# A change to a kernel

A Trainium2 kernel in raw Bass. Each change is traced through the code before it is run; then its result is given, and at the end why.

## The inputs

From the reference program:

~~~python
D_MODEL = 1024
BATCH = 1
SEQ = 1024
DEPTH = 2
DEC_BATCH = 8
DEC_SEQ = 8
PAST_LEN = 4096
PAGE_SIZE = 128
HEAD_DIM = 64
NSA_HEADS = 12
NSA_KV_HEADS = 2
NSA_GROUP = NSA_HEADS // NSA_KV_HEADS
NSA_WIDTH = NSA_HEADS * HEAD_DIM
NSA_KV_WIDTH = NSA_KV_HEADS * HEAD_DIM
CMP_BLOCK = 64
CMP_HIDDEN = 128
SLC_BLOCK = CMP_BLOCK
SLC_TOPN = 16
WINDOW = 512
Q_CHUNK = 64
FORCED_SCORE = 1e4
XATTN_HEADS = 4
XATTN_WIDTH = XATTN_HEADS * HEAD_DIM
N_MEM = 256
POOL_WINDOWS = (2, 4, 8, 16)
POOL_GROUPS = len(POOL_WINDOWS)
POOL_GROUP_DIM = 192
POOL_WIDTH = POOL_GROUPS * POOL_GROUP_DIM
POOL_STATE = max(POOL_WINDOWS) - 1
MIX_WIDTH = NSA_WIDTH + XATTN_WIDTH
NSA_IN_WIDTH = NSA_WIDTH + 6 * NSA_KV_WIDTH + 3 * NSA_HEADS + XATTN_WIDTH
POOL_IN_WIDTH = POOL_WIDTH + XATTN_WIDTH
D_FF = 2816
CONV_WIDTH = 3
REL_BUCKETS = 32
REL_MAX_DIST = 128
N_NSA_LAYERS = (DEPTH + 1) // 2
N_POOL_LAYERS = DEPTH // 2
EPS = 1e-6
NEG_INF = -1e30
kernel_name = 'nsa_pool_hybrid_decode_step'
~~~

The reference program's inputs, by name, type and shape:

~~~text
x_prompt: float32 [1, 1024, 1024]
x_sample: float32 [8, 8, 1024]
cache_nsa_kv: float32 [1, 320, 128, 4, 2, 64]
cache_nsa_win: float32 [1, 8, 512, 2, 2, 64]
cache_mem_kv: float32 [2, 8, 256, 2, 4, 64]
state_pool: float32 [1, 8, 15, 768]
state_ffn_conv: float32 [2, 8, 2, 5632]
page_table: int32 [8, 32]
mem_prompt: float32 [1, 256, 1024]
rel_bias: float32 [32, 12]
g_mix: float32 [2, 1024]
g_mem: float32 [2, 1024]
g_ffn: float32 [2, 1024]
w_in_nsa: float32 [1, 1024, 1828]
q_gain_nsa: float32 [1, 64]
k_gain_nsa: float32 [1, 64]
cmp_pos: float32 [1, 2, 64, 64]
cmp_w1: float32 [1, 2, 64, 64, 128]
cmp_b1: float32 [1, 2, 128]
cmp_w2: float32 [1, 2, 128, 64]
cmp_b2: float32 [1, 2, 64]
w_in_pool: float32 [1, 1024, 1024]
w_pool_grp: float32 [1, 4, 192, 192]
pool_scale: float32 [1, 768]
w_mem_kv: float32 [2, 1024, 512]
xq_gain: float32 [2, 64]
xk_gain: float32 [2, 64]
w_out: float32 [2, 1024, 1024]
w_up: float32 [2, 1024, 5632]
conv_w: float32 [2, 3, 5632]
conv_b: float32 [2, 5632]
w_down: float32 [2, 2816, 1024]
~~~

## The kernel

This version passes the check below. Parts that the changes do not touch are left out, as marked.

~~~python
from contextlib import ExitStack
import math
import numpy as np
import concourse.bass as bass
from concourse import mybir
F32 = mybir.dt.float32
F32R = mybir.dt.float32r
I32 = mybir.dt.int32
ALU = mybir.AluOpType
ACT = mybir.ActivationFunctionType
X = mybir.AxisListType.X
P = 128
# ... lines 13 to 24 left out
G, R = 2, 6
# ... lines 26 to 82 left out
        self.made, self.at = 0, {}
# ... lines 84 to 88 left out
        self.at[t.name] = self.nc.sbuf_base - 4 * math.prod(shape[1:])
# ... lines 90 to 183 left out
        for done, cols, src, after in ((self.tail_rooted, slice(SEQ, T), self.tail(), self.tail_summed),
                                       (self.rooted, slice(0, SEQ), self.body(), self.summed)):
# ... lines 186 to 279 left out
        only = only or range(len(terms))
# ... lines 281 to 300 left out
def project(k, name, w, w_src, n, terms, make_tokens, read, following=(), late_load=None, next_w=None):
    cols = len(terms) * P
    with ExitStack() as ctx:
        taken = k.sem(ctx, name + "_taken")
# ... lines 305 to 333 left out
        def _(pe):
# ... lines 335 to 337 left out
            def multiply(m, j, s):
                ready = (lambda i: tokens.wait_chunk(pe, i)) if isinstance(m, int) and m == 0 else None
                pe.wait_ge(taken, m + 1)
# ... lines 341 to 346 left out
        def _(dve):
            dve.sem_inc(taken, 2)
# ... lines 349 to 351 left out
            def take(m, j, s):
                w.wait_product(dve, m)
                read(dve, m, s).then_inc(taken, 1)
# ... lines 355 to 358 left out
def first_stage(k, ctx, w, x, x_loaded, parts, z, gain):
# ... lines 360 to 409 left out
    taken = k.sem(ctx, "w_in0_taken")
# ... lines 411 to 466 left out
    def _(pe):
# ... lines 468 to 506 left out
        def multiply(m, j, s):
            ready = (lambda i: tokens.wait_chunk(pe, i)) if isinstance(m, int) and m == 0 else None
            pe.wait_ge(taken, m + 1)
# ... lines 510 to 513 left out
        def sums():
            pe.wait_ge(taken, 3)
# ... lines 516 to 565 left out
    def _(dve):
# ... lines 567 to 589 left out
        dve.sem_inc(taken, 2)
# ... lines 591 to 611 left out
        def take(m, j, s):
# ... lines 613 to 618 left out
            last.then_inc(taken, 1)
# ... lines 620 to 847 left out
                m, a, cols = units[u]
                dve.wait_ge(spread, u + 1)
                dve.scalar_tensor_tensor(out=z[:, m, a:a + cols], in0=z[:, m, a:a + cols], scalar=c["gains"][:, m:m + 1],
                                         in1=k.ps[:, 4 + u % 3, 0:cols], op0=ALU.mult, op1=ALU.mult).then_inc(normed, 1)
            def finish(b):
                n = NCS if b < B else NCP
                dve.wait_ge(mapped, b + 1)
                dve.tensor_scalar(kc[:, key_cols(b)], mapped_keys(b, n), c["cmp_b2k"][:, 0:1], None, ALU.add)
                dve.tensor_tensor(comp_v[0:n, b, :], mapped_values(b, n), c["cmp_b2v"][0:n, :], ALU.add).then_inc(finished, 1)
            for b in range(1, B):
                if b < 3:
                    for u in range((b - 1) * SPREAD_IN, b * SPREAD_IN):
                        scale(u)
                elif b < 3 + 2 * G:
                    kv, g = (b - 3) // G, (b - 3) % G
                    ov = rows[1][:, PAGES:PAGES + OWN, :].rearrange("p a (k l g c) -> p k g l a c", k=2, l=L2, g=G)[:, kv, g, :, :, :]
                    dve.wait_ge(own_moved, b - 2)
                    dve.tensor_copy(ov, k.ps[:, 7, :].rearrange("p (a c l) -> p l a c", l=L2, c=2)).then_inc(own_written, 1)
                finish(b - 1)
            def copy_values(i):
                dve.wait_ge(hidden, B)
                dve.wait_ge(values_turned, i + 1)
                dve.tensor_copy(k.vals[:, i // 2, 4 * (i % 2):4 * (i % 2) + 4, :],
                                k.ps[:, 6 + i % 2, :].rearrange("p (t n) -> p t n", t=4)).then_inc(values_copied, 1)
            copy_values(0)
            copy_values(1)
            finish(B - 1)
            finish(B)
            dve.drain()
            dve.tensor_tensor(sq[:, :], kc[:, :], kc[:, :], ALU.mult).then_inc(squared, 1)
            copy_values(2)
            copy_values(3)
            dve.wait_ge(rooted, 1)
            dve.reciprocal(rms[:, :], rms[:, :])
            dve.drain()
            for b in (slice(0, B), slice(B, B + 1)):
                n = NCS if b.start == 0 else NCP
                at = slice(0, B * NCS) if b.start == 0 else key_cols(B)
                dve.scalar_tensor_tensor(out=comp_k[:, b, 0:n], in0=kc[:, at].rearrange("p (b n) -> p b n", n=n), scalar=c["gains"][:, Z_KS:Z_KS + 1],
                                         in1=rms[:, at].rearrange("p (b n) -> p b n", n=n), op0=ALU.mult, op1=ALU.mult)
        @block.scalar
        def _(act):
            def load_half(b, a=PAGES // 2, e=PAGES):
                load_some_pages(k, act, mybir.EngineType.Activation, b, a, e, k.ins["cmp_pages"], rows[b % 2], rows_loaded[b % 2])
            for m in range(NORMED):
                if m >= 2:
                    act.wait_ge(head_summed, m - 1)
                act.activation(head_sq[:, m % 2, :], z[:, m, :], ACT.Square).then_inc(head_squared, 1)
                if m == 1:
                    act.wait_ge(clamped, 1)
                if 1 <= m <= 8:
                    at = PAGES // 2 + (m - 1) % 4 * 4
                    load_half((m - 1) // 4, at, at + 4)
            act.wait_ge(head_summed, NORMED)
            act.activation(in_cuts(head_rstd), head_sums, ACT.Sqrt, bias=c["head_bias"][:, 0:1], scale=c["head_scale"][:, 0:1]).then_inc(head_rooted, 1)
            act.activation(z[:, Z_GATE, :], z[:, Z_GATE, :], ACT.Sigmoid).then_inc(gates_on, 1)
            act.wait_ge(head_inverted, 1)
            act.activation(rstd_parts[:, 0, :], head_rstd, ACT.Copy).then_inc(head_rounded, 1)
            act.wait_ge(bias_ready, 1)
            for b in range(B):
                cols = QP if b < B - 1 else WIDE
                act.wait_ge(hidden, b + 1)
                if b >= 2:
                    act.wait_ge(mapped, b - 1)
                for kv in range(2):
                    last = act.activation(hid[:, b % 2, kv, 0:cols].rearrange("p (g a c) -> p a g c", g=G, c=2),
                                          hidden_bank(b, kv, cols).rearrange("p (a g c) -> p a g c", g=G, c=2), ACT.Gelu_apprx_tanh, bias=bias[:, kv:kv + 1])
                last.then_inc(active, 1)
                if b + 2 < B:
                    load_half(b + 2)
            act.wait_ge(summed, 1)
            act.activation(rms[:, :], key_sums, ACT.Sqrt, bias=c["norm_bias"][:, Z_KS:Z_KS + 1],
                           scale=c["norm_scale"][:, Z_KS:Z_KS + 1]).then_inc(rooted, 1)
def prompt_attention(k, z, gates, area, comp_k, comp_v, mix):
    nc, c = k.nc, k.cst
    WK = WINDOW + P
    CUTW = 3 * P
    NEAR = 2 * P
    SMALL = 4 * P
    RING = 3
# ... lines 928 to 933 stand in the diff
        sel_small = k.sb(ctx, "logits_selected_small", [P, RING, G, SMALL])
        win_small = k.sb(ctx, "logits_window_small", [P, RING, G, SMALL])
        sel_large = k.sb(ctx, "logits_selected_large", [P, RING - 1, G, SEQ])
        win_large = k.sb(ctx, "logits_window_large", [P, RING - 1, G, WK])
        lc = k.sb(ctx, "logits_blocks", [P, 2 * RING, G, NCP])
        mx = k.sb(ctx, "maxima", [P, 2 * RING, G * 3, 3])
        nmx = k.sb(ctx, "negated_maxima", [P, 2 * RING, G * 3])
        sums = k.sb(ctx, "sums", [P, 2 * RING, G * 3])
        coef = k.sb(ctx, "coefficients", [P, 2 * RING, G * 3])
        pt = k.sb(ctx, "probs_turned", [P, 4, 512])
        third = z[:, Z_KC:Z_GATE, :].rearrange("p a n -> p (a n)")
        third_sel = third[:, 0:G * SEQ].rearrange("p (g n) -> p g n", g=G)
        third_win = third[:, G * SEQ:G * (SEQ + WK)].rearrange("p (g n) -> p g n", g=G)
        rows_stored = k.sem(ctx, "rows_stored")
        stored = k.sem(ctx, "windows_stored")
        tails_loaded = k.sem(ctx, "bias_tails_loaded")
        scored = k.sem(ctx, "scored")
        taken = k.sem(ctx, "scores_taken")
        biased = k.sem(ctx, "biased")
        exped = k.sem(ctx, "exped")
        scaled = k.sem(ctx, "probs_scaled")
        turned = k.sem(ctx, "turned")
        copied = k.sem(ctx, "turned_copied")
        valued = k.sem(ctx, "valued")
        placed = k.sem(ctx, "outputs_placed")
        block = ctx.enter_context(nc.Block())
        def slot(u):
            return u // 2 % RING * 2 + u % 2
        def selected(u):
            s = u // 2 % RING
            if u % 2 == 0:
                return sel_small[:, s, :, :]
            return sel_large[:, s, :, :] if s < RING - 1 else third_sel
        def window(u):
            s = u // 2 % RING
            if u % 2 == 0:
                return win_small[:, s, :, :]
            return win_large[:, s, :, :] if s < RING - 1 else third_win
        def widths(u):
            w = (units[u][1] + 1) * P
            return w, w if u % 2 == 0 else WK
        def group_list(u):
            t = units[u][1]
            first = 0 if u % 2 == 0 else t - 4
            every = [("s", y * P, y) for y in range(t + 1)]
            every += [("w", (y - first) * P, y) for y in range(first, t + 1)]
            every += [("c", 0, 0)]
            return [(u, every[y:y + 2]) for y in range(0, len(every), 2)]
        groups, ends = [], []
        for u in range(UN):
            groups += group_list(u)
            ends.append(len(groups))
        NGR = len(groups)
        NB = -(-NGR // 2)
        places = {}
        starts = [0] + [2 * ((ends[2 * p + 1] - 1) // 2) - 1 for p in range(NP)]
        for p in range(NP - 2):
# ... lines 991 to 1003 stand in the diff
            for q in range(L):
                sp.dma_start(k.row_tail[q:ROWS:L, :], k.row_dram[0, :, P - 1 - q:P - 1 - q + TAIL]).then_inc(tails_loaded, 16)
                sp.dma_start(k.row_far[q:ROWS:L, :], k.row_dram[0, :, 0:2]).then_inc(tails_loaded, 16)
            for dst, src in ((k.outs["win_k"][:, :, 0:WINDOW - L], k.ins["win_k"][:, :, L:WINDOW]),
                             (k.outs["win_v"][:, 0:WINDOW - L, :], k.ins["win_v"][:, L:WINDOW, :])):
                sp.dma_start(dst, src).then_inc(stored, 16)
            sp.wait_ge(stored, 2 * 16)
        @block.gpsimd
        def _(pool):
            pool.memset(mix[:, :, TE:T], 0.0)
        @block.tensor
        def _(pe):
# ... lines 1016 to 1023 stand in the diff
                t, keys = ((large, [(Z_KW, first, first + CUTW)]), (small, [(Z_KS, 0, (small + 1) * P)]),
                           (small, [(Z_KW, 0, (small + 1) * P)]), (large, [(Z_KS, 0, wl - 512)]),
                           (large, [(Z_KS, wl - 512, wl)]), (large, [(Z_KW, first + CUTW, first + WK)]))[f]
                for tile, a, e in keys:
                    for g in range(G):
                        d = group_rows(g)
                        last = pe.matmul(bank(at, g)[:, 0:e - a], z[d, i, t * P:(t + 1) * P], z[d, tile, a:e], start=True, stop=True)
                if f in (0, 5):
                    n, t = (CUTW, small) if f == 0 else (WK - CUTW, large)
                    for g in range(G):
                        d = group_rows(g)
                        last = pe.matmul(bank(at, g)[:, n:n + NCP], z[d, i, t * P:(t + 1) * P], comp_k[d, B, 0:NCP], start=True, stop=True)
                last.then_inc(scored, 1)
            def turn(a):
                if a >= NGR:
                    return
                u, group = groups[a]
                if a == 0 or groups[a - 1][0] != u:
                    pe.wait_ge(scaled, u + 1)
                if a >= 3:
                    pe.wait_ge(copied, a - 2)
                for y, (what, col, _) in enumerate(group):
                    src, w = {"s": (selected(u), P), "w": (window(u), P), "c": (lc[:, slot(u), :, :], NCP)}[what]
                    for g in range(G):
                        at_col = (2 * y + g) * P
                        last = pe.transpose(turned_bank(a)[0:w, at_col:at_col + P], src[:, g, col:col + w], c["ident"][:, :])
                last.then_inc(turned, 1)
            def values(a):
                if a >= NGR:
                    return
                u, group = groups[a]
                pe.wait_ge(copied, a + 1)
                first = a == 0 or groups[a - 1][0] != u
                if first and u >= 2:
                    pe.wait_ge(placed, u - 1)
                for y, (what, _, tile) in enumerate(group):
                    for g in range(G):
                        d = group_rows(g)
                        w, v = {"s": (P, k.vals[:, 0, tile, d]), "w": (P, k.vals[:, 1, tile, d]), "c": (NCP, comp_v[0:NCP, B, d])}[what]
                        last = pe.matmul(out(u)[d, :], v, pt[0:w, a % 4, (2 * y + g) * P:(2 * y + g + 1) * P],
                                         start=first and y == 0, stop=what == "c")
                if group[-1][0] == "c":
                    last.then_inc(valued, 1)
            for p in range(2):
                for f in range(PHASES):
                    score(p, f)
            for j in range(-1, NB):
                if j >= 0:
                    for p, f in places.get(2 * j, ()):
                        score(p, f)
                turn(2 * j + 2)
                turn(2 * j + 3)
                if j >= 0:
                    for p, f in places.get(2 * j + 1, ()):
                        score(p, f)
                    values(2 * j)
                    values(2 * j + 1)
        @block.vector
        def _(dve):
            dve.memset(mx[:], LOWEST)
            dve.drain()
            def near(h):
                return k.near_bias[:, h, :]
            def far(h, n):
                return k.near_bias[:, h, 0:1].broadcast_to([P, n])
            def take(dst, src, bias, u, which, x):
                return dve.tensor_tensor_reduce(dst, src, bias, 1.0, LOWEST, ALU.add, ALU.max, mx[:, slot(u), which, x:x + 1])
            def causal(u, at, dst, g, branch):
                w = widths(u)[0]
                n = min(w, NEAR)
                h = units[u][0] + g * R
                last = take(dst[:, g, w - n:w], bank(at, g)[:, w - n:w], near(h)[:, NEAR - n:NEAR], u, g * 3 + branch, 0)
                if w > n:
                    last = take(dst[:, g, 0:w - n], bank(at, g)[:, 0:w - n], far(h, w - n), u, g * 3 + branch, 1)
                return last
            def blocks(u, at, g, col):
                i, t = units[u]
                return take(lc[:, slot(u), g, :], bank(at, g)[:, col:col + NCP], k.block_bias[:, i + g * R, 16 - 2 * t:32 - 2 * t], u, g * 3 + 2, 0)
            def lower(u):
                s = slot(u)
                dve.drain()
                dve.tensor_reduce(nmx[:, s, :], mx[:, s, :, :], X, ALU.max)
                dve.drain()
                dve.tensor_scalar(nmx[:, s, :], nmx[:, s, :], -1.0, None, ALU.mult)
                dve.drain()
                dve.tensor_tensor(lc[:, s, :, :], lc[:, s, :, :], nmx[:, s, 2:6:3].rearrange("p (g o) -> p g o", o=1).broadcast_to([P, G, NCP]),
                                  ALU.add).then_inc(biased, 1)
            def phase(p, f):
                at = p * PHASES + f
                small, large = 2 * p, 2 * p + 1
                i = PERIODS[p][0]
                wl = widths(large)[0]
                dve.wait_ge(scored, at + 1)
                if f == 0:
                    if p == 2:
                        dve.wait_ge(rows_stored, 16)
                    if units[small][1] < 2:
                        dve.memset(mx[:, slot(small), :, 1], LOWEST)
                        dve.drain()
                for g in range(G):
                    h = i + g * R
                    b = bank(at, g)
                    if f == 0:
                        take(window(large)[:, g, 0:P], b[:, 0:P], k.edge_bias[:, h, :], large, g * 3 + 1, 0)
# ... lines 1128 to 1141 left out
                    last.then_inc(taken, 1)
# ... lines 1143 to 1192 left out
        def _(act):
# ... lines 1194 to 1212 left out
            def copy(a):
# ... lines 1214 to 1219 left out
                last.then_inc(copied, 1)
# ... lines 1221 to 1267 left out
def sample_attention(k, octx, zs, comp_k, comp_v, mix, past, spare, past_spare, first, following):
# ... lines 1269 to 1281 left out
    with ExitStack() as ctx:
# ... lines 1283 to 1336 left out
        taken = k.sem(ctx, "scores_taken")
# ... lines 1338 to 1343 left out
        copied = [k.sem(ctx, f"turned_copied{x}") for x in range(2)]
# ... lines 1345 to 1372 left out
        def _(pe):
# ... lines 1374 to 1409 left out
            def score(b, u):
                s = b % BUFFERS
                at = b * NS + u
                if at >= 3:
                    pe.wait_ge(taken, at - 2)
# ... lines 1415 to 1418 left out
            def turn(b, n):
# ... lines 1420 to 1424 left out
                pe.wait_ge(copied[at % 2], at // 2) if at >= 2 else None
# ... lines 1426 to 1429 left out
            def values(b, n):
# ... lines 1431 to 1434 left out
                pe.wait_ge(copied[at % 2], at // 2 + 1)
# ... lines 1436 to 1473 left out
        def copy(eng, b, n):
# ... lines 1475 to 1483 left out
            last.then_inc(copied[at % 2], 1)
# ... lines 1485 to 1526 left out
        def _(dve):
# ... lines 1528 to 1585 left out
            def take(b, u):
# ... lines 1587 to 1589 left out
                if u == 0:
                    dve.tensor_tensor_reduce(lw[0:ROWS, b % 2, 0:WINDOW], bank, k.row_window[:, 0:WINDOW], 1.0, LOWEST, ALU.add, ALU.max,
                                             lw[0:ROWS, b % 2, WIN:WIN + 1]).then_inc(taken, 1)
# ... lines 1593 to 1604 left out
                last.then_inc(taken, 1)
# ... lines 1606 to 1861 left out
def pooled_input(k, w, w_src, x, x_saved, mix, xn, following):
# ... lines 1863 to 1872 left out
    with ExitStack() as ctx:
# ... lines 1874 to 1882 left out
        at = [0]
# ... lines 1884 to 1902 left out
        taken = k.sem(ctx, "banks_taken")
# ... lines 1904 to 1966 left out
        def _(pe):
            w.start_pe(pe)
            def tile(t):
                if t >= 2:
                    pe.wait_ge(taken, t - 1)
                w.multiply(pe, t, t % 2, terms, cut_set(k, t % 2), (lambda i: tokens.wait_chunk(pe, i)) if t == 0 else None)
            def group(n):
# ... lines 1974 to 1976 left out
                if n < 2:
                    pe.wait_ge(taken, NTILES - 1 + n)
# ... lines 1979 to 2002 left out
            pe.wait_ge(taken, 1)
# ... lines 2004 to 2025 left out
        def _(dve):
# ... lines 2027 to 2034 left out
            def take(n):
# ... lines 2036 to 2039 left out
                last.then_inc(taken, 1)
# ... lines 2041 to 2070 left out
            for n in range(2):
# ... lines 2072 to 2074 left out
                last.then_inc(taken, 1)
# ... lines 2076 to 2081 left out
            def query(m):
# ... lines 2083 to 2085 left out
                last.then_inc(taken, 1)
# ... lines 2087 to 2107 left out
        def _(act):
# ... lines 2109 to 2118 left out
            def square(m, sq):
                act.wait_ge(taken, NPC + m + 1)
# ... lines 2121 to 2153 left out
def conv_ffn(k, layer, w, xn, x, following=(), result=None, saved=None):
# ... lines 2155 to 2163 left out
    with ExitStack() as ctx:
# ... lines 2165 to 2172 left out
        taken = k.sem(ctx, "banks_taken")
# ... lines 2174 to 2201 left out
        def _(sp):
# ... lines 2203 to 2216 left out
            if result is not None:
                for m in range(KC):
                    sp.wait_ge(taken, ALL - KC + m + 3)
# ... lines 2220 to 2235 left out
        def _(pe):
            w.start_pe(pe)
            def up_step(p, m, base):
                for av in range(2):
                    t = m * 2 + (base + av)
                    pe.wait_ge(taken, t + 1)
                    ready = (lambda i: norm.wait_chunk(pe, i)) if isinstance(t, int) and t == 0 else None
                    w.multiply(pe, t, av, [(P, h, l) for h, l in up], cut_set(k, av), ready)
            def down_step(p, m, n):
                pe.wait_ge(finished, starts[p] + n + 1)
                for s in range(2):
                    t = m * 2 + (down_base(p) + s)
                    pe.wait_ge(taken, t + 1)
                    w.multiply(pe, t, s, [(P, gh[:, i, :], gl[:, i, :]) for i in range(n)], cut_set(k, s))
            def sums():
                pe.wait_ge(taken, 3)
                norm.pe(pe)
            def last_down(p, n):
                for only in (range(0, n - 1), range(n - 1, n)):
                    pe.wait_ge(finished, starts[p] + only[-1] + 2)
                    for s in range(2):
                        t = down_base(p) + s
                        pe.wait_ge(taken, t + 1)
# ... lines 2259 to 2284 left out
        def _(dve):
            dve.sem_inc(taken, 2)
# ... lines 2287 to 2298 left out
            def first_products():
                for av in range(2):
# ... lines 2301 to 2303 left out
                    last.then_inc(taken, 1)
# ... lines 2305 to 2309 left out
            def convolve(p, m, base):
# ... lines 2311 to 2313 left out
                for av in range(2):
                    ep, es = ext_parts(av)
                    ch = m + (starts[p] + av * FC)
                    if not first:
# ... lines 2318 to 2320 left out
                        last.then_inc(taken, 1)
# ... lines 2322 to 2347 left out
            for p, n in enumerate(PARTS):
# ... lines 2349 to 2353 left out
                with dve.Fori(0, KC // 2) as m:
                    for s in range(2):
# ... lines 2356 to 2358 left out
                        last.then_inc(taken, 1)
# ... lines 2360 to 2388 left out
        k.ps = ctx.enter_context(nc.psum_tensor("banks", [P, 8, 512], F32))
# ... lines 2390 to 2468 left out
    at = np.concatenate([g * PG + np.arange(P) for g in groups] + [g * PG + np.arange(P, PG) for g in groups])
# ... lines 2470 to 2603 left out
    at = {s: c - Z_KS for s, c in enumerate((Z_KC, Z_VC, Z_KS, Z_VS, Z_KW, Z_VW))}
# ... lines 2605 to 2619 left out
~~~

## The check

Each version is built for the chip and then run in the instruction-level simulator with its race detector on. The run must end, and the outputs must be finite and agree with the reference within bounds. A version can fail by a data race, a semaphore race, a deadlock, NaN or inf, wrong values, a read of memory that it has not written, or a refusal by the build. The simulator fills memory that was never written with NaN and refuses most reads of bytes that still belong to an earlier tile.

## Change 1, to the kernel above

~~~diff
--- before.py
+++ after.py
@@ -928,6 +928,7 @@
     PERIODS = [(i, x) for i in range(R) for x in range(QT // 2)]
     NP = len(PERIODS)
     PHASES = 6
+    SB = 4
     units = [(i, t) for i, x in PERIODS for t in (x, QT - 1 - x)]
     UN = len(units)
     with ExitStack() as ctx:
@@ -991,13 +992,13 @@
             for f in range(PHASES):
                 places.setdefault(starts[p] + f * (starts[p + 1] - starts[p]) // PHASES, []).append((p + 2, f))
         def bank(f, g):
-            return k.ps[:, (G * f + g) % 3, :]
+            return k.ps[:, (G * f + g) % SB, :]
         def group_rows(g):
             return slice(g * HD, (g + 1) * HD)
         def out(u):
-            return k.ps[:, 6 + u % 2, 0:P]
+            return k.ps[:, 7, u % 2 * P:(u % 2 + 1) * P]
         def turned_bank(a):
-            return k.ps[:, 3 + a % 3, :]
+            return k.ps[:, SB + a % 3, :]
         @block.sync
         def _(sp):
             sp.dma_start(k.outs["rows"], z[:, Z_KS:Z_GATE, :]).then_inc(rows_stored, 16)
@@ -1016,8 +1017,8 @@
             def score(p, f):
                 i, x = PERIODS[p]
                 at = p * PHASES + f
-                if at >= 1:
-                    pe.wait_ge(taken, G * at - 1)
+                if at >= SB // G:
+                    pe.wait_ge(taken, G * (at - SB // G + 1))
                 small, large = x, QT - 1 - x
                 wl = (large + 1) * P
                 first = (large - 4) * P
~~~

### Trace

1. The hunks in order.
   - Hunk 1 adds `SB = 4`.
   - Hunk 2 moves `bank(f, g)` from PSUM banks 0..2 to 0..3. It moves `out(u)` from a bank per parity (6 or 7) to two 128-column halves of bank 7. It moves `turned_bank(a)` from banks 3..5 to 4..6.
   - Hunk 3 changes the guard of `score` from `at >= 1`, `G * at - 1` to `at >= 2`, `G * (at - 1)` on `taken`.

2. Score ring. With G = 2, phase `at` uses indices 2at and 2at+1 mod 4: at=0 uses banks 0,1; at=1 uses 2,3; at=2 uses 0,1 again. Do the waits cover reuse? The old formula fixes the count: in a ring of 3, index 2at+1 reuses the bank of index 2at-2, whose take is number 2at-1, which is `G * at - 1`. So `taken` rises once per phase and g. Now at=2 waits for 2, meaning phase 0 has been taken; at=3 waits for 4. The last phase is at = 24*6-1 = 143: it waits for 284, and phases 0..141 give 284. Both banks are free each time. The `last.then_inc(taken, 1)` line is printed, although its surroundings are left out.

3. Does a score overrun a bank? Phase 0 writes CUTW + NCP = 384 + 16 = 400 columns, taking NCP as 16 from the `32 - 2 * t` slice. The widest key cut is 512. Both fit in 512 fp32. `score` is issued earlier only as far as its wait allows: phases 0 and 1 start unwaited on four distinct banks. Phase 1 formerly waited for one take, because its second bank was bank 0; that need is gone.

4. Turned ring. `turned_bank` cycles 4,5,6, and `turn(a)` keeps `pe.wait_ge(copied, a - 2)` for a >= 3. For a=3 this waits for copy 0, the reader of bank 4. The period is still three. Columns reach (2*1+1)*128+128 = 512. Banks 4..6 overlap neither 0..3 nor 7, so these groups are disjoint.

5. Accumulation in bank 7. `start=first and y == 0` clears written-bits over the full bank in the quadrants written. Could unit u+1 clear bits while unit u is still accumulating? `values(a)` runs in ascending a, and the "c" group ends each unit before the next begins. The two g outputs lie on partitions 0..63 and 64..127, hence in different quadrants. No two groups are open at once in one quadrant, and clearing does not change data. The sums stay correct.

6. Reading of bank 7. Who orders the reader of `out(u-1)` against the PE writes of `out(u)`? The guard is `if first and u >= 2: pe.wait_ge(placed, u - 1)`, which covers units 0..u-2. That suited one bank per parity. Now the neighbour shares the bank.
   - Unit 0 (t=0) has 3 entries, so groups 0,1. Unit 1 (t=7) has 8+5+1 = 14 entries, so groups 2..8. Unit 2 (t=1) has 5 entries, so groups 9..11.
   - At j=1, `values(2)` writes bank 7 columns 128:256 with no `placed` wait at all, while unit 0's output in columns 0:128 may be being read.
   - At j=4, `values(8)` ends unit 1 and increments `valued`; `values(9)` follows at once, having waited for `placed >= 1`, which is unit 0 only. The reader of unit 1 starts on that `valued`, so PE writes columns 0:128 as the reader reads columns 128:256 of the same bank.

7. Are these a conflict when the bytes differ? The Trainium skill's PSUM page says a TensorE write and a VectorE or ScalarE access to one bank and quadrant collide even at disjoint columns, and that guards must go by bank. Both units use all 128 partitions, so the quadrants coincide.

8. Could `copied` order it indirectly? `values(9)` waits `copied >= 10`. If the copying engine placed unit 1 before copy 9, the read would be ordered. `turn(9)` is issued at j=3 and `turn(11)` before `values(8)` needs only `copied >= 9`, so nothing printed forces the placement before copy 9. The placing code and the copy loop are left out, so that order cannot be checked. A pipeline that copies ahead of `values`, as the PE order of turns before values invites, would leave the placement after copy 9. `scaled` likewise is waited in `turn`, ahead of the values.

9. Last unit: u=47 waits `placed >= 46`, leaving unit 46 unordered in the same way. The fault recurs at each unit boundary.

10. Weighing. The score and turned rings close on their waits, and accumulation stays sound. Bank 7 is left with a guard one unit too weak for a shared bank. The forecast is an unordered PE write beside the placing read, a PSUM bank conflict, first met around units 0 and 1. The remaining doubt is the unseen order of placing and copying.

Verdict before the run: it fails with a data race (chance of passing: 12 in 100).

### Result

The version failed with a data race.

~~~text
PsumBankConflict: PSUM bank conflict (core 0): Activation READ(banks) and the earlier PE WRITE(banks) both use PSUM bank 7, partitions 0-31, and nothing orders them: the earlier instruction is PE instruction #2049 and engine Activation is only synchronized with PE instructions through #2038.
Prior Instruction I-4090 :  PE Matmult wait:S[turned_copied_148]>=4 out=[dt.float32@banks_set+3712:[[4096, 64], [1, 128]]] in=[dt.float32@probs_turned_138_set+1536:[[2048, 128], [1, 128]], dt.float32@compression_weights_then_tables_77_set+5248:[[8192, 128], [1, 64]]] start_tensor_calc=False stop_tensor_calc=False tile_size=(128, 64) tile_position=(0, 0) 
Current Instruction I-8492 : ACT Activation wait:S[valued_149]>=1 out=[dt.float32@x_1_set:[[8736, 128], [1, 128]]] in=[dt.float32@banks_set+3584:[[4096, 128], [1, 128]], 0, 1, 0] func=ActivationFunctionType.Copy  update:S[outputs_placed_150]++1
~~~

## Trying a fix

Step 6 found this. The Activation read at `banks_set+3584` is unit 0's output in bank 7, released by `valued` at 1; the PE write at 3712, waiting for `turned_copied` at 4, is `values(3)` of unit 1. The `out(u)` line put both into one bank.

~~~diff
--- before.py
+++ after.py
@@ -997,7 +997,7 @@
             return slice(g * HD, (g + 1) * HD)
         def out(u):
-            return k.ps[:, 7, u % 2 * P:(u % 2 + 1) * P]
+            return k.ps[:, 6 + u % 2, 0:P]
         def turned_bank(a):
-            return k.ps[:, SB + a % 3, :]
+            return k.ps[:, SB + a % 2, :]
         @block.sync
         def _(sp):
@@ -1042,6 +1042,6 @@
                 if a == 0 or groups[a - 1][0] != u:
                     pe.wait_ge(scaled, u + 1)
-                if a >= 3:
-                    pe.wait_ge(copied, a - 2)
+                if a >= 2:
+                    pe.wait_ge(copied, a - 1)
                 for y, (what, col, _) in enumerate(group):
                     src, w = {"s": (selected(u), P), "w": (window(u), P), "c": (lc[:, slot(u), :, :], NCP)}[what]
~~~

Scores keep banks 0..3, turned probabilities take 4 and 5, outputs 6 and 7, so `placed >= u - 1` again covers each output bank. `turn(a)` waits for copy a-2, the last reader of its bank. The risk is a deadlock: `turn(2j+3)` now needs copy 2j+1 before `values(2j)`. A placement that waits for `values(2j)` or a later group, issued by Activation before that copy, would close a circle; placements likely come later, so passing is more likely than not. Chance of passing: 82 in 100.

The patched version passed the check.

The run confirms that the patched version has neither the race nor the feared deadlock; it was not run on a chip. The patch cures the fault: neighbouring units get separate output banks. The four score banks and their wait stay. Given up are the packing into bank 7 and one of the three turned banks, so a turn can run one copy less ahead. That placements come later was a guess at left-out lines. The hunks were not tested apart.

## Why change 1 failed

The deciding rule is in the Trainium skill's PSUM page: a TensorE write and a ScalarE read collide on bank and quadrant, even at disjoint columns. By that page a chip would be harmed when the two overlap in time: error status, and mostly wrong data read. Before the change, `k.ps[:, 6 + u % 2, 0:P]` kept neighbours in different banks, so `placed` at `u - 1` was enough.

The trace in hindsight. The forecast rests on the real cause. Step 6 decided it, with the guard one unit short, and step 7 supplied the rule for disjoint columns.

Step 8 left open whether the placement came before the copies, since those lines are left out. The message settles it for the first pair: the wait for four copies does not order the write behind unit 0's read. The later boundaries, unit 1 with 2 and unit 46 with 47, were not reached in the failing run; the same race there is likely. The trace named no second fault, and the patched version's run showed none.

To carry over. When PSUM outputs that alternated between two banks are packed into column halves of one bank, recount the reuse guard per bank and quadrant: a wait that covers only the reader of the unit two back does not cover the reader of the unit just before, which now shares the bank.
